# A change to a kernel

A Trainium2 kernel in Tile. Each change is traced through the code before it is run; then its result is given, and at the end why.

## The inputs

From the reference program:

~~~python
D_MODEL = 1024
BATCH = 1
SEQ = 256
DEPTH = 2
DN_HEADS = 8
DN_DK = 128
DN_DV = 128
DN_CONV = 4
DN_CHUNK = 64
SB_HEADS = 8
SB_DH = 64
SB_BLOCK = 128
D_FF = 3584
N_EXPERTS = 8
TOP_K = 2
MOE_BLOCK = 128
EPS = 1e-6
N_DENSE = (DEPTH + 1) // 2
N_MOE = DEPTH // 2
N_BRANCH = 2
DN_QK = DN_HEADS * DN_DK
DN_V = DN_HEADS * DN_DV
SB_W = SB_HEADS * SB_DH
_WIDTHS = (2 * DN_QK + DN_V, DN_V, DN_HEADS, DN_HEADS, SB_W, SB_W, SB_W, N_BRANCH * D_MODEL)
IN_COLS = sum(_WIDTHS)
SPLIT_AT = tuple(int(s) for s in np.cumsum(_WIDTHS)[:-1])
kernel_name = "hybrid_deltanet_stickbreaking_moe_adaln"
_drawn_inputs = setup_inputs
def setup_inputs(seed: int = 0) -> dict:
    key = jax.random.key(seed)
    ks = jax.random.split(key, 26)
    f32 = jnp.float32
    def nrm(k, shape, scale):
        return jax.random.normal(k, shape, f32) * scale
    L = DEPTH
    dt = jnp.exp(jax.random.uniform(ks[9], (L, DN_HEADS), f32, math.log(1e-3), math.log(1e-1)))
    return {
        "x": nrm(ks[0], (BATCH, SEQ, D_MODEL), 1.0),
        "c": nrm(ks[1], (BATCH, D_MODEL), 1.0),
        "ada_w": nrm(ks[2], (L, D_MODEL, 6 * D_MODEL), 0.5 * D_MODEL ** -0.5),
        "ada_b": nrm(ks[3], (L, 6 * D_MODEL), 0.02),
        "norm_mix": 1.0 + nrm(ks[4], (L, D_MODEL), 0.05),
        "norm_ffn": 1.0 + nrm(ks[5], (L, D_MODEL), 0.05),
        "w_in": nrm(ks[6], (L, D_MODEL, IN_COLS), D_MODEL ** -0.5),
        "conv_w": nrm(ks[7], (L, DN_CONV, 2 * DN_QK + DN_V), DN_CONV ** -0.5),
        "dn_a_log": jnp.log(jax.random.uniform(ks[8], (L, DN_HEADS), f32, 1.0, 16.0)),
        "dn_dt_bias": dt + jnp.log(-jnp.expm1(-dt)),
        "dn_out_norm": 1.0 + nrm(ks[10], (L, DN_DV), 0.05),
        "w_up_dn": nrm(ks[11], (L, DN_V, D_MODEL), DN_V ** -0.5),
        "w_up_sb": nrm(ks[12], (L, SB_W, D_MODEL), SB_W ** -0.5),
        "w_out": nrm(ks[13], (L, D_MODEL, D_MODEL), D_MODEL ** -0.5),
        "ffn_w1": nrm(ks[14], (N_DENSE, D_MODEL, D_FF), D_MODEL ** -0.5),
        "ffn_w3": nrm(ks[15], (N_DENSE, D_MODEL, D_FF), D_MODEL ** -0.5),
        "ffn_w2": nrm(ks[16], (N_DENSE, D_FF, D_MODEL), D_FF ** -0.5),
        "router_w": nrm(ks[17], (N_MOE, D_MODEL, N_EXPERTS), D_MODEL ** -0.5),
        "router_b": nrm(ks[18], (N_MOE, N_EXPERTS), 0.01),
        "moe_w1": nrm(ks[19], (N_MOE, N_EXPERTS, D_MODEL, D_FF), D_MODEL ** -0.5),
        "moe_w3": nrm(ks[20], (N_MOE, N_EXPERTS, D_MODEL, D_FF), D_MODEL ** -0.5),
        "moe_w2": nrm(ks[21], (N_MOE, N_EXPERTS, D_FF, D_MODEL), D_FF ** -0.5),
        "final_norm": 1.0 + nrm(ks[22], (D_MODEL,), 0.05),
    }
def setup_inputs(seed=0):
    import zlib
    import numpy as np
    out = dict(_drawn_inputs(seed))
    spreads = {}
    factors = {'norm_mix': 2.989, 'dn_out_norm': 5.083, 'router_b': 32.734, 'norm_ffn': 4.529}
    for name, (base, spread) in spreads.items():
        noise = np.random.default_rng([zlib.crc32(name.encode()), seed]).standard_normal(out[name].shape)
        drawn = base * np.exp(spread * noise) if base else spread * noise
        out[name] = __import__('jax').numpy.asarray(drawn.astype(out[name].dtype))
    for name, factor in factors.items():
        out[name] = (out[name] * factor).astype(out[name].dtype)
    return out
~~~

## The kernel

This version passes the check below. Parts that the changes do not touch are left out, as marked.

~~~python
from collections import deque
from contextlib import ExitStack, contextmanager
from itertools import chain
import numpy as np
import concourse.bass as bass
import concourse.tile as tile
from concourse import mybir
from concourse._compat import with_exitstack
F32 = mybir.dt.float32
F32R = mybir.dt.float32r
BF16 = mybir.dt.bfloat16
I32 = mybir.dt.int32
U32 = mybir.dt.uint32
AF = mybir.ActivationFunctionType
ALU = mybir.AluOpType
AX = mybir.AxisListType
P = 128
S = 256
D = 1024
KC = D // P
H = 8
HP = H // 2
CH = 64
NCH = S // CH
DEPTH = 2
DFF = 3584
NE = 8
SBH = 8
SBD = 64
EPS = 1e-6
NEG = -1e30
C_K, C_V, C_Z, C_BA, C_SQ, C_SK, C_SV, C_GD, C_GS = 1024, 2048, 3072, 4096, 4112, 4624, 5136, 5648, 6672
CST = {}
def constants():
    cols, at = [], 0
    def put(name, a):
        nonlocal at
        CST[name] = (at, at + a.shape[1])
        at += a.shape[1]
        cols.append(a.astype(np.float32))
    p = np.arange(P)[:, None]
    j = np.arange(P)[None, :]
    c = p % CH
    e = np.arange(CH)[None, :]
    put("ident", p == j)
    put("t64", c <= e)
    put("sl", e < c)
# ... lines 48 to 51 left out
    put("before", p < j)
    put("iota", np.broadcast_to(j, (P, P)))
    CST["kept"] = (0, at)
    tri = np.where(p < j, 0.0, NEG)
    put("mask", np.concatenate([tri, np.zeros((P, P)), tri], axis=1))
    return np.ascontiguousarray(np.concatenate(cols, axis=1))
_CST = constants()
@with_exitstack
def trunk_kernel(
    ctx: ExitStack,
    tc: tile.TileContext,
    x_in, c_in, ada_w, ada_b, norm_mix, norm_ffn, w_in, conv_w, dn_a_log, dn_dt_bias, dn_out_norm,
    w_up_dn, w_up_sb, w_out, ffn_w1, ffn_w3, ffn_w2, router_w, router_b, moe_w1, moe_w3, moe_w2,
    final_norm, cst_in, out, tap=lambda name, ap: None, stop=None,
):
    nc = tc.nc
    V, A, G, T = nc.vector, nc.scalar, nc.gpsimd, nc.tensor
    pc = ctx.enter_context(tc.tile_pool(name="pc", bufs=1))
    pw = ctx.enter_context(tc.tile_pool(name="pw", bufs=1))
    fixed = dict(raw=3, sm=28)
    phase_m = dict(hi=3, lo=3, r8=4, r4=2, f8=6, f4=6, t2=6, i2=5, s2=4)
    banks_m = dict(g=2, s=2, a=3, v=1)
    phase_f = dict(raw2=3, hi=6, lo=6, r8=2, f4=4, t2=4, t2r=4)
    phase_b = dict(raw2=2, hi=5, lo=5, r8=4, f8=1, f4=4, t2=5, t2r=4, xn=2, pe=4, pte=2)
    pools = dict(raw=pw, sm=pc)
    bufs = dict(fixed)
    uid = [0]
    def mk(tag, shape, dt=F32):
        uid[0] += 1
        import sys
        fr=sys._getframe(1)
        while fr.f_code.co_name in ('bank','sm'): fr=fr.f_back
        return pools[tag].tile(shape, dt, tag=tag, name=f"{tag}_{fr.f_code.co_name}{fr.f_lineno}_{uid[0]}", bufs=bufs[tag])
    @contextmanager
    def phase(name, tags, banks):
        with (
            tc.tile_pool(name=name, bufs=1) as pool,
            tc.tile_pool(name=name + "p", bufs=1, space=bass.MemoryType.PSUM) as pp,
        ):
            for t, n in tags.items():
                pools[t], bufs[t] = pool, n
            for t, n in banks.items():
                pools[t], bufs[t] = pp, n
            yield
        for t in tags:
            del pools[t]
    def bank(tag):
        return mk(tag, [P, 512])
    def sm(shape, dt=F32):
        n = int(np.prod(shape[1:]))
        t = mk("sm", [P, 16], dt)
        r = t[:, :n]
        if len(shape) == 3:
            r = r.rearrange("p (a b) -> p a b", b=shape[2])
        return r
    csil = pc.tile([P, KC], F32, tag="csil", name="csil")
    nc.scalar.dma_start(csil, c_in[0].rearrange("(k p) -> p k", p=P))
    A.activation(csil, csil, AF.Silu)
    kept = CST["kept"][1]
    cst = pc.tile([P, kept], F32, tag="cst", name="cst")
    nc.scalar.dma_start(cst, cst_in[:, 0:kept])
    C = {k: cst[:, a:b] for k, (a, b) in CST.items() if b <= kept}
    ident = C["ident"]
    ones = pc.tile([P, P], F32, tag="ones", name="ones")
    G.memset(ones, 1.0)
    identb = pc.tile([P, P], BF16, tag="identb", name="identb")
    maskb = pc.tile([P, 3 * P], BF16, tag="maskb", name="maskb")
    A.copy(identb, ident)
    x = pc.tile([P, 2, D], F32, tag="x", name="x")
    nc.scalar.dma_start(x, x_in[0].rearrange("(b p) d -> p b d", p=P))
    cols = [pc.tile([P, 80], F32, tag=f"cols{l}", name=f"cols{l}") for l in range(DEPTH)]
    convc = [pc.tile([P, 4, 24], F32, tag=f"conv{l}", name=f"conv{l}") for l in range(DEPTH)]
    hrow = pc.tile([P, 2, 2 * H], F32, tag="hrow", name="hrow")
# ... lines 125 to 138 left out
        ps = bank("a")
# ... lines 140 to 145 left out
    modc = [pc.tile([P, 48], F32, tag=f"mod{l}", name=f"mod{l}") for l in range(DEPTH)]
    def ada_unit(l, m, acc, q):
        raw = mk("raw", [P, 2048])
        rv = raw.rearrange("p (k n) -> p k n", n=D)
# ... lines 150 to 152 left out
        for k in range(2):
# ... lines 154 to 156 left out
            else:
                V.scalar_tensor_tensor(acc, rv[:, k, :], s, acc, ALU.mult, ALU.add)
    def ada_end(l, m, acc):
        ps = bank("a")
        for j in range(KC):
            T.matmul(ps[:, j : j + 1], acc[:, j * P : (j + 1) * P], ones[:, 0:1], start=True, stop=True)
        V.tensor_add(modc[l][:, m * KC : (m + 1) * KC], ps[:, 0:KC], cols[l][:, m * KC : (m + 1) * KC])
    ada_todo = []
    def ada_queue(l, mods):
        for m in mods:
            acc = []
            for q in range(4):
                def unit(l=l, m=m, q=q, acc=acc):
                    if q == 0:
                        acc.append(mk("f4", [P, D]))
                    ada_unit(l, m, acc[0], q)
                    if q == 3:
                        ada_end(l, m, acc[0])
                ada_todo.append(unit)
    def ada_tick(n=1):
        for _ in range(n):
            if ada_todo:
                ada_todo.pop(0)()
    awc = [pc.tile([P, 2, KC], F32, tag=f"aw{l}", name=f"aw{l}") for l in range(DEPTH)]
    def rsqrt(v, shape):
        n = int(np.prod(shape[1:]))
        y, a, b = sm([P, n]), sm([P, n]), sm([P, n])
        V.tensor_scalar(y.bitcast(I32), v.bitcast(I32), -0.5, 1597463007.0, ALU.mult, ALU.add)
        for _ in range(3):
            V.tensor_mul(a, y, y)
            V.scalar_tensor_tensor(b, a, -0.5, v, ALU.mult, ALU.mult)
            V.scalar_tensor_tensor(y, b, 1.5, y, ALU.add, ALU.mult)
        return y
    turn = [0]
    def load(src, kc, n):
        turn[0] += 1
        raw = mk("raw2" if "raw2" in pools and turn[0] % 2 else "raw", [P, 2048])
        rv = raw[:, : kc * n].rearrange("p (k n) -> p k n", n=n)
        nc.sync.dma_start(rv, src)
        return rv
    def split(part, kc, n):
        hi = mk("hi", [P, 1024], F32R)
        lo = mk("lo", [P, 1024], F32R)
        hv = hi[:, : kc * n].rearrange("p (k n) -> p k n", n=n)
        lv = lo[:, : kc * n].rearrange("p (k n) -> p k n", n=n)
        A.copy(hv, part)
        V.tensor_sub(lv, part, hv.bitcast(F32))
        return hv, lv
    pieces = deque()
    def fill(n):
        for _ in range(n):
            while pieces and next(pieces[0], pieces) is pieces:
                pieces.popleft()
    def drain(gens):
        for g in gens:
            for _ in g:
                pass
    def until(g):
        while g in pieces:
            fill(1)
    def gemm_t(src, kc, n, act, each):
        xh, xl = act
        rv = load(src.rearrange("(k p) n -> p k n", p=P), kc, n)
        for b0 in range(n // 256):
            ps = bank("g")
            pv = ps.rearrange("p (b t) -> p b t", t=S)
            for b in range(2):
                cb = 2 * b0 + b
                hv, lv = split(rv[:, :, cb * P : (cb + 1) * P], kc, P)
                for k in range(kc):
                    T.matmul(pv[:, b, :], hv[:, k, :], xh[:, k, :], start=(k == 0), stop=False)
                for k in range(kc):
                    T.matmul(pv[:, b, :], hv[:, k, :], xl[:, k, :], start=False, stop=False)
                for k in range(kc):
                    T.matmul(pv[:, b, :], lv[:, k, :], xh[:, k, :], start=False, stop=(k == kc - 1))
                if b == 0:
                    yield
            each(b0, pv)
            yield
    def gemm_n(src, act, each):
        xh, xl = act
        rv = load(src.rearrange("(k p) n -> p k n", p=P), KC, 256)
        parts = [split(rv[:, 4 * q : 4 * q + 4, :], 4, 256) for q in range(2)]
        ps = bank("g")
        pv = ps.rearrange("p (b t) -> p b t", t=256)
        for b in range(2):
            w = slice(b * P, (b + 1) * P)
            for q, (hv, lv) in enumerate(parts):
                for i in range(4):
                    k = 4 * q + i
                    T.matmul(pv[:, b, :], xh[:, k, w], hv[:, i, :], start=(k == 0), stop=False)
                    T.matmul(pv[:, b, :], xl[:, k, w], hv[:, i, :], start=False, stop=False)
                for i in range(4):
                    k = 4 * q + i
                    T.matmul(pv[:, b, :], xh[:, k, w], lv[:, i, :], start=False, stop=(k == KC - 1))
            if b == 0:
                yield
        each(pv)
        yield
    ssp = pc.tile([P, 2, 4], F32, tag="ssp", name="ssp")
    def sumsq(b, w, part):
        junk = mk("t2", [P, 512])[:, : w.stop - w.start]
        A.activation(junk, x[:, b, w], AF.Square, accum_out=ssp[:, b, part : part + 1])
    def inv_rms(parts):
        v = sm([P, 2])
        V.tensor_reduce(v, ssp[:, :, 0:parts], AX.X, ALU.add)
        V.tensor_scalar(v, v, 1.0 / D, EPS, ALU.mult, ALU.add)
        return rsqrt(v, [P, 2])
    def unit_rows(parts):
        r = inv_rms(parts)
        xn = []
        for b in range(2):
            t = mk("f4", [P, D])
            V.tensor_scalar(t, x[:, b, :], r[:, b : b + 1], None, ALU.mult)
            xn.append(t)
        return xn
    def normed(l, first, xn):
        m_sh, m_sc = (0, 1) if first else (3, 4)
        w0 = 48 if first else 56
        aw = awc[l][:, 0 if first else 1]
        V.scalar_tensor_tensor(
            aw, modc[l][:, m_sc * KC : (m_sc + 1) * KC], 1.0, cols[l][:, w0 : w0 + KC], ALU.add, ALU.mult
        )
        hh = mk("r8", [P, KC, S], F32R)
        hl = mk("r8", [P, KC, S], F32R)
        for g in range(KC // 2):
            ps = bank("a")
            pv = ps.rearrange("p (k t) -> p k t", t=S)
            for k in range(2):
                for b in range(2):
                    kc = 2 * g + k
                    T.transpose(pv[:, k, b * P : (b + 1) * P], xn[b][:, kc * P : (kc + 1) * P], ident)
            h32 = mk("t2", [P, 512]).rearrange("p (k t) -> p k t", t=S)
            affine(hh[:, 2 * g : 2 * g + 2, :], hl[:, 2 * g : 2 * g + 2, :], h32, pv, l, 0 if first else 1, m_sh, 2 * g)
        return hh, hl
    def affine(hi, lo, h32, pv, l, i, m_sh, kc0):
        for k in range(2):
            aw = awc[l][:, i, kc0 + k : kc0 + k + 1]
            sh = modc[l][:, m_sh * KC + kc0 + k : m_sh * KC + kc0 + k + 1]
            A.activation(hi[:, k, :], pv[:, k, :], AF.Identity, bias=sh, scale=aw)
            V.tensor_scalar(h32[:, k, :], pv[:, k, :], aw, sh, ALU.mult, ALU.add)
        V.tensor_sub(lo, h32, hi.bitcast(F32))
    def narrow_weights(src, n):
        raw = mk("t2", [P, 512])[:, : KC * n].rearrange("p (k n) -> p k n", n=n)
        nc.scalar.dma_start(raw, src.rearrange("(k p) n -> p k n", p=P))
        w = mk("hi", [P, 1024], F32R)
        G.memset(w.bitcast(F32), 0.0)
        wv = w.rearrange("p (k n) -> p k n", n=P)
        A.copy(wv[:, :, 0:n], raw)
        V.tensor_sub(wv[:, :, n : 2 * n], raw, wv[:, :, 0:n].bitcast(F32))
        return wv
    def narrow(wv, n, act):
        ps = bank("a")
        for i, part in enumerate(act):
            for k in range(KC):
                T.matmul(ps[:, 0:S], wv[:, k, :], part[:, k, :], start=(i == 0 and k == 0), stop=(i == 1 and k == KC - 1))
        t = mk("t2", [P, 512])
        A.copy(t[0 : 2 * n, 0:S], ps[0 : 2 * n, 0:S])
        ps = bank("a")
        for b in range(2):
            T.transpose(ps[:, 2 * n * b : 2 * n * (b + 1)], t[0 : 2 * n, b * P : (b + 1) * P], ident[0 : 2 * n, 0 : 2 * n])
        return ps[:, 0 : 4 * n].rearrange("p (b h n) -> p b n h", b=2, h=2)
    def gate_rows(l, m):
        gt = mk("f4", [P, D])
        for j in range(2):
            ps = bank("a")
            for i in range(4):
                kc = 4 * j + i
                dg = mk("t2", [P, 512])[:, :P]
                V.tensor_scalar(dg, ident, modc[l][:, m * KC + kc : m * KC + kc + 1], None, ALU.mult)
                T.matmul(ps[:, i * P : (i + 1) * P], ones, dg, start=True, stop=True)
            A.copy(gt[:, j * 512 : (j + 1) * 512], ps)
        return gt
    def mixer(l, act, wba):
        wl = w_in[l]
        ba = pc.tile([P, 2, 16], F32, tag="ba", name=f"ba{l}")
        V.tensor_reduce(ba, narrow(wba, 16, act), AX.X, ALU.add)
        bg = pc.tile([P, 2, 16], F32, tag="bg", name=f"bg{l}")
        e0, e1, e2 = sm([P, 2, H]), sm([P, 2, H]), sm([P, 2, H])
        A.activation(e0, ba[:, :, 0:H], AF.Exp, scale=-1.0)
        V.tensor_scalar(e0, e0, 1.0, None, ALU.add)
        V.reciprocal(bg[:, :, 0:H], e0)
        nega = sm([P, H])
        A.activation(nega, hrow[:, l, H : 2 * H], AF.Exp)
        V.tensor_tensor(e1, ba[:, :, H : 2 * H], hrow[:, l, 0:H].unsqueeze(1).broadcast_to([P, 2, H]), ALU.add)
        A.activation(e2, e1, AF.Abs)
        A.activation(e2, e2, AF.Exp, scale=-1.0)
        A.activation(e2, e2, AF.Ln, bias=1.0)
        V.scalar_tensor_tensor(e1, e1, 0.0, e2, ALU.max, ALU.add)
        V.scalar_tensor_tensor(
            bg[:, :, H : 2 * H], e1, -1.0, nega.unsqueeze(1).broadcast_to([P, 2, H]), ALU.mult, ALU.mult
        )
        hs = pc.tile([P, 6, HP, NCH], F32, tag="hs", name=f"hs{l}")
        pks = [bank("a")[:, 0:24].rearrange("p (k q n) -> p k q n", n=2, q=HP) for _ in range(2)]
        for n in range(NCH):
            pk = pks[n % 2]
            r = slice((n % 2) * CH, (n % 2) * CH + CH)
            for hp in range(2):
                o = slice(hp * CH, hp * CH + CH)
                bsl = bg[r, n // 2, hp : H : 2]
                gsl = bg[r, n // 2, H + hp : 2 * H : 2]
# ... lines 358 to 391 left out
        elast = pc.tile([P, NCH, H], F32, tag="elast", name=f"elast{l}")
# ... lines 393 to 395 left out
        A.activation(df, df, AF.Exp, scale=-1.0)
# ... lines 397 to 427 left out
        def natural(ct):
            ps = bank("v")
            pn = ps.rearrange("p (n d) -> p n d", d=P)
            for n in range(NCH):
                T.transpose(pn[:, n, :], ct[:, n].rearrange("p h c -> p (h c)"), ident)
            return pn
        def inv_norm(ct):
            sqr = mk("t2", [P, NCH, P])
            A.activation(sqr, ct.rearrange("p n h c -> p n (h c)"), AF.Square)
            ps = bank("s")
            for n in range(NCH):
                T.matmul(ps[:, n : n + 1], sqr[:, n, :], ones[:, 0:1], start=True, stop=True)
            v = sm([P, NCH])
            V.tensor_scalar(v, ps[:, 0:NCH], EPS, None, ALU.add)
            return rsqrt(v, [P, NCH])
# ... lines 443 to 452 left out
        def on_q(p, pv):
            ct = qT[:, p]
            conv(pv, 2 * p, ct)
            rq = inv_norm(ct)
            V.tensor_scalar(rqs[:, p], rq, float(P**-0.5), None, ALU.mult)
        def on_v(p, pv):
            ct = mk("t2", [P, NCH, 2, CH])
            conv(pv, 16 + 2 * p, ct)
            pn = natural(ct)
            V.tensor_tensor(vb[:, p], pn, beta[:, p].unsqueeze(2).broadcast_to([P, NCH, P]), ALU.mult)
# ... lines 463 to 465 left out
        def proj(base, u, each):
            yield from gemm_t(wl[:, base + 256 * u : base + 256 * u + 256], KC, 256, act, lambda _, pv: each(u, pv))
        def z_unit(u):
            yield from proj(C_Z, u, lambda u, pv: A.activation(zs[:, 2 * u : 2 * u + 2, :], pv, AF.Silu))
            ada_tick()
        def sq_unit(u):
            if u == 0:
                late["sqk"] = mk("f8", [P, 8, S])
            yield from proj(
                C_SQ, u,
                lambda u, pv: A.activation(late["sqk"][:, 2 * u : 2 * u + 2, :], pv, AF.Copy, scale=SBD**-0.5),
            )
        def sk_unit(u):
            yield from proj(C_SK, u, lambda u, pv: A.copy(late["sqk"][:, 4 + 2 * u : 6 + 2 * u, :], pv))
        def sv_unit(u):
            yield from gemm_n(wl[:, C_SV + 256 * u : C_SV + 256 * u + 256], act,
                              lambda pv: A.copy(sv[:, :, 256 * u : 256 * u + 256], pv))
# ... lines 483 to 489 left out
        def inner(f, src, dec, dst):
            pv = bank("a").rearrange("p (i e) -> p i e", e=CH)
            for i in range(8):
                q, n = 2 * f + i // NCH, i % NCH
                for hp in range(2):
                    o = slice(hp * CH, hp * CH + CH)
                    T.matmul(pv[o, i, :], kT[:, q, n, hp, :], src[:, q, n, hp, :], start=True, stop=True)
            V.tensor_tensor(dst[:, 8 * f : 8 * f + 8], pv, dec[:, 8 * f : 8 * f + 8], ALU.mult)
        def inner_q():
            for f in range(2):
                inner(f, qT, du, qk)
                for p in (2 * f, 2 * f + 1):
                    V.tensor_tensor(qT[:, p], qT[:, p], er[:, p], ALU.mult)
                    V.tensor_tensor(kn[:, p], kn[:, p], egl[:, p].unsqueeze(2).broadcast_to([P, NCH, P]), ALU.mult)
                yield
# ... lines 505 to 507 left out
        def blocks(lhsT, rhs):
            pv = bank("a").rearrange("p (i e) -> p i e", e=CH)
            for i in range(8):
                for hp in range(2):
                    o = slice(hp * CH, hp * CH + CH)
                    T.matmul(pv[o, i, :], lhsT[o, i, :], rhs[o, i, :], start=True, stop=True)
            return pv
# ... lines 515 to 589 left out
        def gs_unit(u):
            if u == 0:
                late["ms"] = mk("f8", [P, KC, S])
            yield from proj(
                C_GS, u, lambda u, pv: A.copy(late["ms"][:, 2 * u : 2 * u + 2, :], pv)
            )
            ada_tick()
        def gd_unit(u):
            if u == 0:
                late["gd"] = mk("f8", [P, KC, S])
            yield from proj(
                C_GD, u, lambda u, pv: A.activation(late["gd"][:, 2 * u : 2 * u + 2, :], pv, AF.Tanh, scale=0.5)
            )
            ada_tick()
        def up_sb_unit(u):
            def each(b0, pv):
                ms = late["ms"][:, 4 * u + 2 * b0 : 4 * u + 2 * b0 + 2, :]
                V.scalar_tensor_tensor(ms, ms, 1.0, pv, ALU.add, ALU.mult)
            yield from gemm_t(w_up_sb[l][:, 512 * u : 512 * u + 512], 4, 512, (oh, ol), each)
            ada_tick()
        def side():
            st, gs = stick(), chain.from_iterable(gs_unit(u) for u in range(4))
            for _ in st:
                yield
                if next(gs, gs) is not gs:
                    yield
            yield from gs
            for u in range(4):
                ms = late["ms"][:, 2 * u : 2 * u + 2, :]
                A.activation(ms, ms, AF.Tanh, scale=0.5)
# ... lines 620 to 624 left out
        for _ in range(6):
# ... lines 626 to 628 left out
        for _ in range(12):
# ... lines 630 to 641 left out
        for n in range(NCH):
# ... lines 643 to 669 left out
            for h in range(H):
                o = slice((h % 2) * CH, (h % 2) * CH + CH)
                T.matmul(po[o, h // 2, :], qT[:, h // 2, n, h % 2, :], st[:, h, :], start=True, stop=False)
                T.matmul(po[o, h // 2, :], qk[o, (h // 2) * NCH + n, :], vn[o, h // 2, :], start=False, stop=True)
            if n < NCH - 1:
                st = new
            sqr = mk("i2", [P, HP, P])
            A.activation(sqr, po, AF.Square)
            ss, v, s2 = sm([P, HP]), sm([P, HP]), sm([P, HP])
            V.tensor_reduce(ss, sqr, AX.X, ALU.add)
            V.tensor_mul(s2, rqs[:, :, n], rqs[:, :, n])
            V.scalar_tensor_tensor(v, ss, 1.0 / P, s2, ALU.mult, ALU.mult)
            V.tensor_scalar(v, v, EPS, None, ALU.add)
            rr = rsqrt(v, [P, HP])
            V.tensor_mul(rr, rr, rqs[:, :, n])
            on = mk("i2", [P, HP, P])
            V.tensor_tensor(on, po, rr.unsqueeze(2).broadcast_to([P, HP, P]), ALU.mult)
            fill(2)
            pT = bank("v")
            for q in range(HP):
                T.transpose(pT[:, q * P : (q + 1) * P], on[:, q, :], ident)
            of = mk("i2", [P, H, CH])
            V.scalar_tensor_tensor(
                of, pT.rearrange("p (h c) -> p h c", c=CH), cols[l][:, 64:65], zs[:, :, tw], ALU.mult, ALU.mult
            )
            A.copy(th[:, :, tw], of)
            V.tensor_sub(tl[:, :, tw], of, th[:, :, tw].bitcast(F32))
        tap(f"th{l}", th.bitcast(F32))
        fill(1000)
        drain([gd_unit(u) for u in range(4)])
        tap(f"osb{l}", oh.bitcast(F32))
        ms, gd = late["ms"], late["gd"]
        mh = mk("r8", [P, KC, S], F32R)
        ml = mk("r8", [P, KC, S], F32R)
        for u in range(4):
            def on_dn(_, pv, u=u):
                w = slice(2 * u, 2 * u + 2)
                V.scalar_tensor_tensor(gd[:, w, :], gd[:, w, :], 1.0, pv, ALU.add, ALU.mult)
                V.tensor_add(ms[:, w, :], ms[:, w, :], gd[:, w, :])
                A.activation(mh[:, w, :], ms[:, w, :], AF.Copy, scale=0.5)
                V.scalar_tensor_tensor(
                    ml[:, w, :], ms[:, w, :], 0.5, mh[:, w, :].bitcast(F32), ALU.mult, ALU.subtract
                )
            drain([gemm_t(w_up_dn[l][:, 256 * u : 256 * u + 256], KC, 256, (th, tl), on_dn)])
            ada_tick()
        tap(f"mh{l}", mh.bitcast(F32))
        gt = gate_rows(l, 2)
        for u in range(4):
            def on_out(pv, u=u):
                w = slice(256 * u, 256 * u + 256)
                t = mk("t2", [P, 2, 256])
                V.tensor_tensor(t, pv, gt[:, w].unsqueeze(1).broadcast_to([P, 2, 256]), ALU.mult)
                V.tensor_add(x[:, :, w], x[:, :, w], t)
                for b in range(2):
                    sumsq(b, w, u)
            drain([gemm_n(w_out[l][:, 256 * u : 256 * u + 256], (mh, ml), on_out)])
            ada_tick()
        tap(f"xm{l}", x)
    def ffn(l, j, act):
        gt = gate_rows(l, 5)
        acc = [[bank("a") for _ in range(2)] for _ in range(2)]
        NF = DFF // 256
        for f in range(NF):
            w = slice(256 * f, 256 * f + 256)
            sl = mk("t2", [P, 2, S])
            drain([gemm_t(ffn_w1[j][:, w], KC, 256, act, lambda _, pv: A.activation(sl, pv, AF.Silu))])
            gh = mk("t2r", [P, 512], F32R).rearrange("p (k t) -> p k t", t=S)
            gl = mk("t2r", [P, 512], F32R).rearrange("p (k t) -> p k t", t=S)
            def on3(_, pv):
                V.tensor_mul(sl, sl, pv)
                A.copy(gh, sl)
                V.tensor_sub(gl, sl, gh.bitcast(F32))
            drain([gemm_t(ffn_w3[j][:, w], KC, 256, act, on3)])
            rv = load(ffn_w2[j][w, :].rearrange("(k p) n -> p k n", p=P), 2, D)
            for k in range(2):
                hv, lv = split(rv[:, k : k + 1, :], 1, D)
                for b in range(2):
                    tw = slice(b * P, (b + 1) * P)
                    for nb in range(2):
                        nw = slice(512 * nb, 512 * nb + 512)
                        first, last = f == 0 and k == 0, f == NF - 1 and k == 1
                        T.matmul(acc[b][nb], gh[:, k, tw], hv[:, 0, nw], start=first, stop=False)
                        T.matmul(acc[b][nb], gh[:, k, tw], lv[:, 0, nw], start=False, stop=False)
                        T.matmul(acc[b][nb], gl[:, k, tw], hv[:, 0, nw], start=False, stop=last)
            ada_tick(2)
        for b in range(2):
            for nb in range(2):
                nw = slice(512 * nb, 512 * nb + 512)
                t = mk("t2", [P, 512])
                V.tensor_mul(t, acc[b][nb], gt[:, nw])
                V.tensor_add(x[:, b, nw], x[:, b, nw], t)
                sumsq(b, nw, nb)
        tap(f"xf{l}", x)
    def route(j, act, wr):
        rb = pc.tile([P, NE], F32, tag="rb", name="rb")
        nc.scalar.dma_start(rb, router_b[j : j + 1, :].partition_broadcast(P))
        rt = pc.tile([P, 6, 2, NE], F32, tag="rt", name="rt")
        lg, oa, wt, pos, tmp = (rt[:, i] for i in range(5))
        V.tensor_reduce(lg, narrow(wr, NE, act), AX.X, ALU.add)
        V.tensor_tensor(lg, lg, rb.unsqueeze(1).broadcast_to([P, 2, NE]), ALU.add)
        m8, i8 = sm([P, 2, NE]), sm([P, 2, NE], U32)
        for b in range(2):
            V.max(m8[:, b, :], lg[:, b, :])
            V.max_index(i8[:, b, :], m8[:, b, :], lg[:, b, :])
        top = sm([P, 2, 2])
        V.tensor_copy(top, i8[:, :, 0:2])
        wgt = sm([P, 2, 2])
        V.tensor_sub(wgt, m8[:, :, 0:2], m8[:, :, 0:1].broadcast_to([P, 2, 2]))
        A.activation(wgt, wgt, AF.Exp)
        den = sm([P, 2])
        V.tensor_reduce(den, wgt, AX.X, ALU.add)
        V.reciprocal(den, den)
        V.tensor_tensor(wgt, wgt, den.unsqueeze(2).broadcast_to([P, 2, 2]), ALU.mult)
        io = C["iota"][:, 0:NE]
        for b in range(2):
            V.tensor_scalar(oa[:, b, :], io, top[:, b, 0:1], None, ALU.is_equal)
            V.tensor_scalar(tmp[:, b, :], io, top[:, b, 1:2], None, ALU.is_equal)
            V.tensor_scalar(wt[:, b, :], oa[:, b, :], wgt[:, b, 0:1], None, ALU.mult)
            V.scalar_tensor_tensor(wt[:, b, :], tmp[:, b, :], wgt[:, b, 1:2], wt[:, b, :], ALU.mult, ALU.add)
        V.tensor_add(oa, oa, tmp)
        ps = bank("a")
        T.matmul(ps[:, 0:NE], C["before"], oa[:, 0, :], start=True, stop=True)
        T.matmul(ps[:, NE : 2 * NE], C["before"], oa[:, 1, :], start=True, stop=False)
        T.matmul(ps[:, NE : 2 * NE], ones, oa[:, 0, :], start=False, stop=True)
        V.tensor_copy(pos, ps[:, 0 : 2 * NE].rearrange("p (b n) -> p b n", n=NE))
        ps = bank("a")
        T.matmul(ps[:, 0:NE], ones, oa[:, 0, :], start=True, stop=False)
        T.matmul(ps[:, 0:NE], ones, oa[:, 1, :], start=False, stop=True)
        most = pc.tile([P, 1], F32, tag="most", name="most")
        mosti = pc.tile([P, 1], I32, tag="mosti", name="mosti")
        V.tensor_reduce(most, ps[:, 0:NE], AX.X, ALU.max)
        V.tensor_copy(mosti, most)
        return oa, wt, pos, mosti
    def experts(l, j, xnh, xnl, oa, wt, pos, fm, fresh):
        pes = {}
        def gather(e0):
            pe = mk("pe", [P, 2, 2, P], F32R)
            pes[e0 // 2] = pe
            for e in range(2):
                for b in range(2):
                    V.tensor_scalar(
                        pe[:, b, e, :], C["iota"], pos[:, b, e0 + e : e0 + e + 1], oa[:, b, e0 + e : e0 + e + 1],
                        ALU.is_equal, ALU.mult,
                    )
            gh = mk("r8", [P, KC, 2 * P], F32R)
            gl = mk("r8", [P, KC, 2 * P], F32R)
            for g in range(KC // 2):
                ps = bank("a")
                pv = ps.rearrange("p (k t) -> p k t", t=2 * P)
                for k in range(2):
                    kc = 2 * g + k
                    n = 0
                    for b in range(2):
                        for src in (xnh, xnl):
                            T.matmul(
                                pv[:, k, :], src[:, b, kc * P : (kc + 1) * P],
                                pe[:, b].rearrange("p e s -> p (e s)"),
                                start=(n == 0), stop=(n == 3),
                            )
# ... lines 829 to 831 left out
            return gh, gl
        def halves(src, kc, n):
            rv = load(src.rearrange("(k p) n -> p k n", p=P), kc, n)
            for i in range(2):
                yield split(rv[:, i * kc // 2 : (i + 1) * kc // 2, :], kc // 2, n)
# ... lines 837 to 847 left out
        NF = DFF // 512
        st = {}
        def begin(e):
            ps = bank("a")
            for b in range(2):
                T.matmul(
                    ps[:, S : S + 1], pes[e // 2][:, b, e % 2, :].bitcast(F32), wt[:, b, e : e + 1],
                    start=(b == 0), stop=(b == 1),
                )
            for b in range(2):
                T.transpose(ps[:, b * P : (b + 1) * P], pes[e // 2][:, b, e % 2, :].bitcast(F32), ident)
            pte = mk("pte", [P, S], F32R)
            A.copy(pte, ps[:, 0:S])
            ws = sm([P, 1])
            V.tensor_copy(ws, ps[:, S : S + 1])
            st[e] = (pte, ws, [bank("a"), bank("a")])
# ... lines 864 to 874 left out
        def turned(s1):
            pg = bank("a")
            for k in range(4):
                T.transpose(pg[:, k * P : (k + 1) * P], s1[:, k * P : (k + 1) * P], ident)
            gh = mk("t2r", [P, 512], F32R)
            gl = mk("t2r", [P, 512], F32R)
            A.copy(gh, pg)
            V.tensor_sub(gl, pg, gh.bitcast(F32))
            return gh, gl
        def down(e, f, gh, gl):
            ye = st[e][2]
            for u in range(2):
                r0 = 512 * f + 256 * u
                for i, (hv, lv) in enumerate(halves(moe_w2[j, e][r0 : r0 + 256, :], 2, D)):
                    kk = 2 * u + i
                    gs = slice(kk * P, (kk + 1) * P)
                    first, last = f == 0 and kk == 0, f == NF - 1 and kk == 3
                    for nb in range(2):
                        nw = slice(512 * nb, 512 * nb + 512)
                        T.matmul(ye[nb], gh[:, gs], hv[:, 0, nw], start=first, stop=False)
                        T.matmul(ye[nb], gl[:, gs], hv[:, 0, nw], start=False, stop=False)
                    for nb in range(2):
                        nw = slice(512 * nb, 512 * nb + 512)
                        T.matmul(ye[nb], gh[:, gs], lv[:, 0, nw], start=False, stop=last)
        def finish(e):
            pte, ws, ye = st.pop(e)
            yh = mk("f4", [P, D], F32R)
            yl = mk("f4", [P, D], F32R)
            for nb in range(2):
                nw = slice(512 * nb, 512 * nb + 512)
                A.activation(yh[:, nw], ye[nb], AF.Copy, scale=ws)
                V.scalar_tensor_tensor(yl[:, nw], ye[nb], ws, yh[:, nw].bitcast(F32), ALU.mult, ALU.subtract)
            for b in range(2):
                for nb in range(2):
                    nw = slice(512 * nb, 512 * nb + 512)
                    ps = bank("a")
                    T.matmul(ps, pte[:, b * P : (b + 1) * P], yh[:, nw], start=True, stop=False)
                    T.matmul(ps, pte[:, b * P : (b + 1) * P], yl[:, nw], start=False, stop=True)
                    if fresh and e == 0:
                        A.copy(fm[:, b, nw], ps)
                    else:
                        V.tensor_add(fm[:, b, nw], fm[:, b, nw], ps)
        gath = {0: gather(0)}
        late = None
        for e in range(NE):
            begin(e)
            for f in range(NF):
                h = hidden(e, f)
# ... lines 923 to 930 left out
                late = (e, f, s1)
                if e % 2 == 1 and f == 3 and e < NE - 1:
                    gath[(e + 1) // 2] = gather(e + 1)
        g = turned(late[2])
        down(late[0], late[1], *g)
        finish(late[0])
    def moe(l, j):
        wr = narrow_weights(router_w[j], NE)
        xn = unit_rows(4)
        act = normed(l, False, xn)
        xnh = mk("xn", [P, 2, D], F32R)
        xnl = mk("xn", [P, 2, D], F32R)
        for b in range(2):
            A.copy(xnh[:, b, :], xn[b])
            V.tensor_sub(xnl[:, b, :], xn[b], xnh[:, b, :].bitcast(F32))
        oa, wt, pos, most = route(j, act, wr)
        fm = mk("f8", [P, 2, D])
        experts(l, j, xnh, xnl, oa, wt, pos, fm, True)
        many = nc.values_load(most[0:1, 0:1], min_val=0, max_val=S)
        with tc.If(many > P):
            V.tensor_scalar(pos, pos, float(-P), None, ALU.add)
            experts(l, j, xnh, xnl, oa, wt, pos, fm, False)
        gt = gate_rows(l, 5)
        for b in range(2):
            t = mk("f4", [P, D])
            for h in range(2):
                w = slice(512 * h, 512 * h + 512)
                V.tensor_mul(t[:, w], fm[:, b, w], gt[:, w])
                V.tensor_add(x[:, b, w], x[:, b, w], t[:, w])
                sumsq(b, w, h)
    with phase("m0", phase_m, banks_m):
        setup(0)
        ada_queue(0, [1, 0])
        ada_tick(4)
        for b in range(2):
            for h in range(2):
                sumsq(b, slice(512 * h, 512 * h + 512), h)
        ada_tick(2)
        xn = unit_rows(2)
        ada_tick(2)
        wba = narrow_weights(w_in[0][:, C_BA : C_BA + 16], 16)
        act = normed(0, True, xn)
        tap("h0", act[0].bitcast(F32))
        setup(1)
        ada_queue(0, [2, 3, 4, 5])
        mixer(0, act, wba)
        ada_tick(99)
    with phase("f0", phase_f, dict(g=3, a=5)):
        ada_queue(1, range(6))
        ffn(0, 0, normed(0, False, unit_rows(4)))
        ada_tick(99)
    if stop == "l0":
        nc.sync.dma_start(out[0].rearrange("(b p) d -> p b d", p=P), x)
        return
    with phase("m1", phase_m, banks_m):
        wba = narrow_weights(w_in[1][:, C_BA : C_BA + 16], 16)
        mixer(1, normed(1, True, unit_rows(2)), wba)
    with phase("e1", phase_b, dict(g=2, a=6)):
        moe(1, 0)
        fn = mk("f4", [P, D])
        nc.scalar.dma_start(fn, final_norm.unsqueeze(0).partition_broadcast(P))
        r = inv_rms(2)
        for b in range(2):
            V.scalar_tensor_tensor(x[:, b, :], x[:, b, :], r[:, b : b + 1], fn, ALU.mult, ALU.mult)
            nc.sync.dma_start(out[0].rearrange("(b p) d -> p b d", p=P)[:, b, :], x[:, b, :])
_INS = [
    "x", "c", "ada_w", "ada_b", "norm_mix", "norm_ffn", "w_in", "conv_w", "dn_a_log", "dn_dt_bias", "dn_out_norm",
    "w_up_dn", "w_up_sb", "w_out", "ffn_w1", "ffn_w3", "ffn_w2", "router_w", "router_b", "moe_w1", "moe_w3",
    "moe_w2", "final_norm",
]
_OUTS = [((1, S, D), "float32")]
def kernel(**inputs):
# ... lines 1003 to 1006 left out
    for name in _INS:
        a = np.ascontiguousarray(inputs[name])
        arrays[f"in_{name}_dram"] = a
        args.append(nc.dram_tensor(f"in_{name}_dram", a.shape, mybir.dt.from_np(a.dtype), kind="ExternalInput").ap())
    arrays["in_cst_dram"] = _CST
    args.append(nc.dram_tensor("in_cst_dram", _CST.shape, F32, kind="ExternalInput").ap())
    for i, (shape, dtype) in enumerate(_OUTS):
        dt = mybir.dt.from_np(np.dtype(dtype))
        args.append(nc.dram_tensor(f"out_{i}_dram", shape, dt, kind="ExternalOutput").ap())
# ... lines 1016 to 1020 left out
~~~

## The check

Each version is built for the chip and then run in the instruction-level simulator with its race detector on. The run must end, and the outputs must be finite and agree with the reference within bounds. A version can fail by a data race, a semaphore race, a deadlock, NaN or inf, wrong values, a read of memory that it has not written, or a refusal by the build. The simulator fills memory that was never written with NaN and refuses most reads of bytes that still belong to an earlier tile. Tile gives a tile its slot at its first write; tiles of one tag take their slots in the order in which the code first writes them, while other ready work may be reordered; a deadlock over slots is found when the kernel is built.

## Change 1, to the kernel above

~~~diff
--- before.py
+++ after.py
@@ -68,12 +68,12 @@
     V, A, G, T = nc.vector, nc.scalar, nc.gpsimd, nc.tensor
     pc = ctx.enter_context(tc.tile_pool(name="pc", bufs=1))
     pw = ctx.enter_context(tc.tile_pool(name="pw", bufs=1))
-    fixed = dict(raw=3, sm=28)
-    phase_m = dict(hi=3, lo=3, r8=4, r4=2, f8=6, f4=6, t2=6, i2=5, s2=4)
+    fixed = dict(raw=3, hi=3, lo=3, sm=28)
+    phase_m = dict(r8=4, r4=2, f8=6, f4=6, t2=6, i2=5, s2=4)
     banks_m = dict(g=2, s=2, a=3, v=1)
-    phase_f = dict(raw2=3, hi=6, lo=6, r8=2, f4=4, t2=4, t2r=4)
-    phase_b = dict(raw2=2, hi=5, lo=5, r8=4, f8=1, f4=4, t2=5, t2r=4, xn=2, pe=4, pte=2)
-    pools = dict(raw=pw, sm=pc)
+    phase_f = dict(raw2=3, hi2=3, lo2=3, r8=2, f4=4, t2=4, t2r=4)
+    phase_b = dict(raw2=2, hi2=2, lo2=2, r8=4, f8=1, f4=4, t2=5, t2r=4, xn=2, pe=4, pte=2)
+    pools = dict(raw=pw, hi=pw, lo=pw, sm=pc)
     bufs = dict(fixed)
     uid = [0]
     def mk(tag, shape, dt=F32):
@@ -82,6 +82,12 @@
         fr=sys._getframe(1)
         while fr.f_code.co_name in ('bank','sm'): fr=fr.f_back
         return pools[tag].tile(shape, dt, tag=tag, name=f"{tag}_{fr.f_code.co_name}{fr.f_lineno}_{uid[0]}", bufs=bufs[tag])
+    turn = {}
+    def ring(kind):
+        own = bufs[kind + "2"] if kind + "2" in pools else 0
+        i = turn.get(kind, 0)
+        turn[kind] = (i + 1) % (bufs[kind] + own)
+        return kind if i < bufs[kind] else kind + "2"
     @contextmanager
     def phase(name, tags, banks):
         with (
@@ -92,6 +98,7 @@
                 pools[t], bufs[t] = pool, n
             for t, n in banks.items():
                 pools[t], bufs[t] = pp, n
+            turn.clear()
             yield
         for t in tags:
             del pools[t]
@@ -187,16 +194,14 @@
             V.scalar_tensor_tensor(b, a, -0.5, v, ALU.mult, ALU.mult)
             V.scalar_tensor_tensor(y, b, 1.5, y, ALU.add, ALU.mult)
         return y
-    turn = [0]
     def load(src, kc, n):
-        turn[0] += 1
-        raw = mk("raw2" if "raw2" in pools and turn[0] % 2 else "raw", [P, 2048])
+        raw = mk(ring("raw"), [P, 2048])
         rv = raw[:, : kc * n].rearrange("p (k n) -> p k n", n=n)
         nc.sync.dma_start(rv, src)
         return rv
     def split(part, kc, n):
-        hi = mk("hi", [P, 1024], F32R)
-        lo = mk("lo", [P, 1024], F32R)
+        hi = mk(ring("hi"), [P, 1024], F32R)
+        lo = mk(ring("lo"), [P, 1024], F32R)
         hv = hi[:, : kc * n].rearrange("p (k n) -> p k n", n=n)
         lv = lo[:, : kc * n].rearrange("p (k n) -> p k n", n=n)
         A.copy(hv, part)
@@ -258,10 +263,18 @@
         junk = mk("t2", [P, 512])[:, : w.stop - w.start]
         A.activation(junk, x[:, b, w], AF.Square, accum_out=ssp[:, b, part : part + 1])
     def inv_rms(parts):
-        v = sm([P, 2])
+        v, y, t, h = sm([P, 2]), sm([P, 2]), sm([P, 2]), sm([P, 2])
         V.tensor_reduce(v, ssp[:, :, 0:parts], AX.X, ALU.add)
         V.tensor_scalar(v, v, 1.0 / D, EPS, ALU.mult, ALU.add)
-        return rsqrt(v, [P, 2])
+        V.tensor_scalar(y.bitcast(I32), v.bitcast(I32), -0.5, 1597463007.0, ALU.mult, ALU.add)
+        V.tensor_scalar(h, v, -0.5, None, ALU.mult)
+        cols = [slice(b, b + 1) for b in range(2)]
+        for _ in range(3):
+            for c in cols:
+                V.scalar_tensor_tensor(t[:, c], y[:, c], h[:, c], y[:, c], ALU.mult, ALU.mult)
+            for c in cols:
+                V.scalar_tensor_tensor(y[:, c], t[:, c], 1.5, y[:, c], ALU.add, ALU.mult)
+        return y
     def unit_rows(parts):
         r = inv_rms(parts)
         xn = []
@@ -270,13 +283,16 @@
             V.tensor_scalar(t, x[:, b, :], r[:, b : b + 1], None, ALU.mult)
             xn.append(t)
         return xn
-    def normed(l, first, xn):
-        m_sh, m_sc = (0, 1) if first else (3, 4)
-        w0 = 48 if first else 56
+    def scales(l, first):
+        m_sc, w0 = (1, 48) if first else (4, 56)
         aw = awc[l][:, 0 if first else 1]
         V.scalar_tensor_tensor(
             aw, modc[l][:, m_sc * KC : (m_sc + 1) * KC], 1.0, cols[l][:, w0 : w0 + KC], ALU.add, ALU.mult
         )
+        return aw
+    def normed(l, first, xn):
+        scales(l, first)
+        m_sh = 0 if first else 3
         hh = mk("r8", [P, KC, S], F32R)
         hl = mk("r8", [P, KC, S], F32R)
         for g in range(KC // 2):
@@ -299,7 +315,7 @@
     def narrow_weights(src, n):
         raw = mk("t2", [P, 512])[:, : KC * n].rearrange("p (k n) -> p k n", n=n)
         nc.scalar.dma_start(raw, src.rearrange("(k p) n -> p k n", p=P))
-        w = mk("hi", [P, 1024], F32R)
+        w = mk(ring("hi"), [P, 1024], F32R)
         G.memset(w.bitcast(F32), 0.0)
         wv = w.rearrange("p (k n) -> p k n", n=P)
         A.copy(wv[:, :, 0:n], raw)
@@ -320,14 +336,15 @@
         gt = mk("f4", [P, D])
         for j in range(2):
             ps = bank("a")
-            for i in range(4):
-                kc = 4 * j + i
-                dg = mk("t2", [P, 512])[:, :P]
-                V.tensor_scalar(dg, ident, modc[l][:, m * KC + kc : m * KC + kc + 1], None, ALU.mult)
-                T.matmul(ps[:, i * P : (i + 1) * P], ones, dg, start=True, stop=True)
+            dg = mk("t2", [P, 4, P])
+            V.tensor_tensor(
+                dg, ident.unsqueeze(1).broadcast_to([P, 4, P]),
+                modc[l][:, m * KC + 4 * j : m * KC + 4 * j + 4].unsqueeze(2).broadcast_to([P, 4, P]), ALU.mult,
+            )
+            T.matmul(ps, ones, dg.rearrange("p k n -> p (k n)"), start=True, stop=True)
             A.copy(gt[:, j * 512 : (j + 1) * 512], ps)
         return gt
-    def mixer(l, act, wba):
+    def mixer(l, act, wba, router=None):
         wl = w_in[l]
         ba = pc.tile([P, 2, 16], F32, tag="ba", name=f"ba{l}")
         V.tensor_reduce(ba, narrow(wba, 16, act), AX.X, ALU.add)
@@ -695,6 +712,7 @@
             A.copy(th[:, :, tw], of)
             V.tensor_sub(tl[:, :, tw], of, th[:, :, tw].bitcast(F32))
         tap(f"th{l}", th.bitcast(F32))
+        gt = gate_rows(l, 2)
         fill(1000)
         drain([gd_unit(u) for u in range(4)])
         tap(f"osb{l}", oh.bitcast(F32))
@@ -713,7 +731,6 @@
             drain([gemm_t(w_up_dn[l][:, 256 * u : 256 * u + 256], KC, 256, (th, tl), on_dn)])
             ada_tick()
         tap(f"mh{l}", mh.bitcast(F32))
-        gt = gate_rows(l, 2)
         for u in range(4):
             def on_out(pv, u=u):
                 w = slice(256 * u, 256 * u + 256)
@@ -722,6 +739,10 @@
                 V.tensor_add(x[:, :, w], x[:, :, w], t)
                 for b in range(2):
                     sumsq(b, w, u)
+                if router:
+                    router.columns(u)
+            if router and u == 0:
+                router.begin()
             drain([gemm_n(w_out[l][:, 256 * u : 256 * u + 256], (mh, ml), on_out)])
             ada_tick()
         tap(f"xm{l}", x)
@@ -760,33 +781,65 @@
                 V.tensor_add(x[:, b, nw], x[:, b, nw], t)
                 sumsq(b, nw, nb)
         tap(f"xf{l}", x)
-    def route(j, act, wr):
-        rb = pc.tile([P, NE], F32, tag="rb", name="rb")
-        nc.scalar.dma_start(rb, router_b[j : j + 1, :].partition_broadcast(P))
-        rt = pc.tile([P, 6, 2, NE], F32, tag="rt", name="rt")
+    rb = pc.tile([P, NE], F32, tag="rb", name="rb")
+    rw = pc.tile([P, 2, KC, NE], F32, tag="rw", name="rw")
+    rt = pc.tile([P, 6, 2, NE], F32, tag="rt", name="rt")
+    class Router:
+        def __init__(self, l, j):
+            nc.scalar.dma_start(rb, router_b[j : j + 1, :].partition_broadcast(P))
+            nc.scalar.dma_start(rw[:, 0], router_w[j].rearrange("(k p) n -> p k n", p=P))
+            self.l = l
+        def begin(self):
+            aw = scales(self.l, False)
+            V.tensor_tensor(rw[:, 1], rw[:, 0], aw.unsqueeze(2).broadcast_to([P, KC, NE]), ALU.mult)
+            ps = bank("a")
+            for k in range(KC):
+                sh = modc[self.l][:, 3 * KC + k : 3 * KC + k + 1]
+                T.matmul(ps[0:NE, 0:1], rw[:, 0, k, :], sh, start=(k == 0), stop=(k == KC - 1))
+            c, dg = sm([P, 1]), sm([P, NE])
+            V.tensor_copy(c[0:NE], ps[0:NE, 0:1])
+            V.tensor_scalar(dg[0:NE], ident[0:NE, 0:NE], c[0:NE], None, ALU.mult)
+            ps = bank("a")
+            T.matmul(ps[:, 0:NE], ones[0:NE, :], dg[0:NE], start=True, stop=True)
+            V.tensor_add(rb, rb, ps[:, 0:NE])
+            self.acc = bank("s")
+        def columns(self, g):
+            ps = bank("a")
+            pv = ps.rearrange("p (k t) -> p k t", t=S)
+            for k in range(2):
+                kc = 2 * g + k
+                for b in range(2):
+                    T.transpose(pv[:, k, b * P : (b + 1) * P], x[:, b, kc * P : (kc + 1) * P], ident)
+            xt = mk("t2", [P, 512])
+            A.copy(xt, ps)
+            for k in range(2):
+                T.matmul(
+                    self.acc[0:NE, 0:S], rw[:, 1, 2 * g + k, :], xt[:, k * S : (k + 1) * S],
+                    start=(g == 0 and k == 0), stop=(g == KC // 2 - 1 and k == 1),
+                )
+        def end(self, r):
+            t = mk("t2", [P, 512])
+            A.copy(t[0:NE, 0:S], self.acc[0:NE, 0:S])
+            ps = bank("a")
+            for b in range(2):
+                T.transpose(ps[:, b * NE : (b + 1) * NE], t[0:NE, b * P : (b + 1) * P], ident[0:NE, 0:NE])
+            for b in range(2):
+                V.scalar_tensor_tensor(
+                    rt[:, 0, b], ps[:, b * NE : (b + 1) * NE], r[:, b : b + 1], rb, ALU.mult, ALU.add
+                )
+    def route():
         lg, oa, wt, pos, tmp = (rt[:, i] for i in range(5))
-        V.tensor_reduce(lg, narrow(wr, NE, act), AX.X, ALU.add)
-        V.tensor_tensor(lg, lg, rb.unsqueeze(1).broadcast_to([P, 2, NE]), ALU.add)
         m8, i8 = sm([P, 2, NE]), sm([P, 2, NE], U32)
         for b in range(2):
             V.max(m8[:, b, :], lg[:, b, :])
             V.max_index(i8[:, b, :], m8[:, b, :], lg[:, b, :])
         top = sm([P, 2, 2])
         V.tensor_copy(top, i8[:, :, 0:2])
-        wgt = sm([P, 2, 2])
-        V.tensor_sub(wgt, m8[:, :, 0:2], m8[:, :, 0:1].broadcast_to([P, 2, 2]))
-        A.activation(wgt, wgt, AF.Exp)
-        den = sm([P, 2])
-        V.tensor_reduce(den, wgt, AX.X, ALU.add)
-        V.reciprocal(den, den)
-        V.tensor_tensor(wgt, wgt, den.unsqueeze(2).broadcast_to([P, 2, 2]), ALU.mult)
-        io = C["iota"][:, 0:NE]
-        for b in range(2):
-            V.tensor_scalar(oa[:, b, :], io, top[:, b, 0:1], None, ALU.is_equal)
-            V.tensor_scalar(tmp[:, b, :], io, top[:, b, 1:2], None, ALU.is_equal)
-            V.tensor_scalar(wt[:, b, :], oa[:, b, :], wgt[:, b, 0:1], None, ALU.mult)
-            V.scalar_tensor_tensor(wt[:, b, :], tmp[:, b, :], wgt[:, b, 1:2], wt[:, b, :], ALU.mult, ALU.add)
-        V.tensor_add(oa, oa, tmp)
+        io = C["iota"][:, 0:NE].unsqueeze(1).broadcast_to([P, 2, NE])
+        eq = sm([P, 2, NE])
+        V.tensor_tensor(eq, io, top[:, :, 0:1].broadcast_to([P, 2, NE]), ALU.is_equal)
+        V.tensor_tensor(tmp, io, top[:, :, 1:2].broadcast_to([P, 2, NE]), ALU.is_equal)
+        V.tensor_add(oa, eq, tmp)
         ps = bank("a")
         T.matmul(ps[:, 0:NE], C["before"], oa[:, 0, :], start=True, stop=True)
         T.matmul(ps[:, NE : 2 * NE], C["before"], oa[:, 1, :], start=True, stop=False)
@@ -799,6 +852,16 @@
         mosti = pc.tile([P, 1], I32, tag="mosti", name="mosti")
         V.tensor_reduce(most, ps[:, 0:NE], AX.X, ALU.max)
         V.tensor_copy(mosti, most)
+        wgt = sm([P, 2, 2])
+        V.tensor_sub(wgt, m8[:, :, 0:2], m8[:, :, 0:1].broadcast_to([P, 2, 2]))
+        A.activation(wgt, wgt, AF.Exp)
+        den = sm([P, 2])
+        V.tensor_reduce(den, wgt, AX.X, ALU.add)
+        V.reciprocal(den, den)
+        V.tensor_tensor(wgt, wgt, den.unsqueeze(2).broadcast_to([P, 2, 2]), ALU.mult)
+        V.tensor_tensor(wt, eq, wgt[:, :, 0:1].broadcast_to([P, 2, NE]), ALU.mult)
+        V.tensor_tensor(tmp, tmp, wgt[:, :, 1:2].broadcast_to([P, 2, NE]), ALU.mult)
+        V.tensor_add(wt, wt, tmp)
         return oa, wt, pos, mosti
     def experts(l, j, xnh, xnl, oa, wt, pos, fm, fresh):
         pes = {}
@@ -934,23 +997,22 @@
         g = turned(late[2])
         down(late[0], late[1], *g)
         finish(late[0])
-    def moe(l, j):
-        wr = narrow_weights(router_w[j], NE)
-        xn = unit_rows(4)
-        act = normed(l, False, xn)
+    def moe(l, j, r):
+        oa, wt, pos, most = route()
         xnh = mk("xn", [P, 2, D], F32R)
         xnl = mk("xn", [P, 2, D], F32R)
         for b in range(2):
-            A.copy(xnh[:, b, :], xn[b])
-            V.tensor_sub(xnl[:, b, :], xn[b], xnh[:, b, :].bitcast(F32))
-        oa, wt, pos, most = route(j, act, wr)
+            A.activation(xnh[:, b, :], x[:, b, :], AF.Copy, scale=r[:, b : b + 1])
+            V.scalar_tensor_tensor(
+                xnl[:, b, :], x[:, b, :], r[:, b : b + 1], xnh[:, b, :].bitcast(F32), ALU.mult, ALU.subtract
+            )
+        gt = gate_rows(l, 5)
         fm = mk("f8", [P, 2, D])
         experts(l, j, xnh, xnl, oa, wt, pos, fm, True)
         many = nc.values_load(most[0:1, 0:1], min_val=0, max_val=S)
         with tc.If(many > P):
             V.tensor_scalar(pos, pos, float(-P), None, ALU.add)
             experts(l, j, xnh, xnl, oa, wt, pos, fm, False)
-        gt = gate_rows(l, 5)
         for b in range(2):
             t = mk("f4", [P, D])
             for h in range(2):
@@ -984,9 +1046,12 @@
         return
     with phase("m1", phase_m, banks_m):
         wba = narrow_weights(w_in[1][:, C_BA : C_BA + 16], 16)
-        mixer(1, normed(1, True, unit_rows(2)), wba)
+        router = Router(1, 0)
+        mixer(1, normed(1, True, unit_rows(2)), wba, router)
+        rms = inv_rms(4)
+        router.end(rms)
     with phase("e1", phase_b, dict(g=2, a=6)):
-        moe(1, 0)
+        moe(1, 0, rms)
         fn = mk("f4", [P, D])
         nc.scalar.dma_start(fn, final_norm.unsqueeze(0).partition_broadcast(P))
         r = inv_rms(2)
~~~

### Trace

1. Hunks in order.
 - Pool tables: `hi`/`lo` move to `pw` with 3 slots each; `hi2`/`lo2` join phases f and b.
 - `ring(kind)` picks a tag from a counter; `phase` clears it; `load`, `split` and `narrow_weights` use it.
 - `inv_rms` inlines the Newton steps per column, with `sm` tiles v, y, t, h.
 - `scales` is cut out of `normed`.
 - `gate_rows`: one [P,4,P] diagonal and one 512-column matmul per half.
 - `mixer` takes `router`; `gt` moves ahead of `fill(1000)`; `begin`/`columns` run around `w_out`.
 - `Router`: `rb`, `rw`, `rt` in `pc`, banks "a" and "s".
 - `route` is vectorised and reordered.
 - `moe` builds xnh/xnl from x and takes `gt` before `experts`.
 - Phases m1 and e1 pass `rms`.

2. Slots. Phase f: `hi` 3 + `hi2` 3 = 6, as before; the ring runs i = 0,1,2 → "hi", 3,4,5 → "hi2", 6 wraps to 0. Phase b: 3 + 2 = 5, as before. Phase m: own = 0, so always "hi", 3. `raw` does likewise: 3+3 and 3+2. `ada_unit` may take "raw" without moving the counter, but the counter selects only a tag, and Tile gives the slot, so a drift costs order and no bytes. `del pools[t]` removes "hi2" at phase exit, so `kind + "2" in pools` is false in m1. No stale pool is reached.

3. Space. Phase m keeps its total: hi/lo 24 KiB merely move to `pw`. Phases f and b also keep theirs. `rb` and `rt` already lived in `pc`. New is `rw`, 2·8·8·4 = 512 bytes per partition. Phase m's printed tags come near 190 KiB with `raw`, if s2 tiles are 2 KiB; `pc` adds roughly 17 KiB, but lines 48 to 51 and parts of setup and mixer are left out, so the total cannot be formed. Growth is 512 bytes; a small risk stays open.

4. `inv_rms`. h = -0.5v. The first op gives t = (y·h)·y = -0.5vy²; the second gives y = (t+1.5)·y. Trips 0, 1 and 2 are the same Newton step as in `rsqrt`. h[:, c] is a [P,1] pointer scalar. The name `cols` is local there, and `scales` still sees the outer list. Same values up to rounding.

5. `gate_rows`. dg[p,k,n] = ident[p,n]·modc[p,4j+k]; ones.T @ dg puts modc[n,4j+k] at column k·128+n. For j=1, k=3 that is chunk 7. The output is 512 fp32, exactly one bank, and dg is 2 KiB in a 2 KiB t2 slot. It closes.

6. Does the earlier `gt` in layer 0 read modc m=2 before it is written? The queue is [2,3,4,5], so m=2 is the first four units, with `ada_end` at the fourth. The four `z_unit`s tick once each. zs of all heads is read by `scalar_tensor_tensor(of, ...)` from chunk 0 on, so the four projections precede it, and later `fill(2)` calls resume whichever generator stands at its final yield; `gs_unit`s tick too. The setup of `pieces` is partly left out, but four ticks before the end of the loop follow from those reads. Layer 1's modc is complete after `ada_tick(99)` in f0.

7. Can `gt` deadlock on f4? In m there are six slots. After the chunk loop `qk` and similar tiles have no reader left, so a slot is released by earlier instructions. In e1 there are four slots: gt holds one for all experts, while `finish` takes yh and yl. Would a strict rotation return to gt's slot? The passing `ffn` answers: gt is held while six ada accumulators are first written in a four-slot f4, which only a free-pool choice permits. Three free slots serve yh and yl, and later t. After the `If`, gt is only read, like fm. No cycle.

8. Algebra of the router. The old logit is Σ(x·r·aw + sh)·W + rb. New: `rw[:,1]` = W·aw; acc = Σ x·W·aw; `end` computes acc·r + rb, with rb raised by Σ sh·W. `begin`: eight matmuls (start at k=0, stop at k=7) yield [8,1]; c goes on a diagonal [8,8]; ones[0:8].T @ dg yields c along columns on all partitions. It matches. modc uses 3·KC + k for the shift and `scales` uses m=4 with w0=56, as `normed(l, False)` did. `awc[1][:,1]` is also written here, before `gather` in e1 can need it.

9. `columns(u)`. It runs in `on_out` after `V.tensor_add(x[:, :, w]...)` for w = 256u..256u+255, which are chunks 2u and 2u+1, exactly those it transposes. u=0: chunks 0,1, start at k=0. u=2: chunks 4,5, no flags. u=3: chunks 6,7, stop at k=1. Does another start clear acc's bits? The Trainium skill's PSUM page says `first_mm` clears the whole bank over the written quadrants. acc holds its own "s" tile, and the transposes and gemms write "a" and "g" banks, so nothing else touches it. Between calls acc is only held; `end` reads it in m1, before the phase closes. Earlier "s" users such as `inv_norm` have readers before `begin`, and stick is drained by `fill(1000)`.

10. `end`. t[0:8, 0:256] is written from acc before two transposes read it; these fill ps columns 0..15. The `scalar_tensor_tensor` has one PSUM tensor, r as pointer and rb in SBUF, within the one-PSUM-input rule. rt[:,0] is lg in `route`, all 16 values written.

11. `route`. eq is the one-hot of top 1 and tmp of top 2; oa is their sum before the position matmuls. Afterwards wt = eq·w0 + tmp·w1. tmp is scaled only after oa has read it. eq fits 16 words. The old in-place oa sequence gives the same numbers.

12. Lifetime of rms. It is an `sm` tile in `pc`, 28 slots. After it come t and h, then route's six, while its last readers are the xnh/xnl lines; Tile holds the slot for them. ssp parts 0..3 come from `sumsq(b, w, u)` for all u before `inv_rms(4)`. xnh = x·r rounded and xnl = x·r − xnh equal the old pair up to rounding; Copy with a pointer scale has the form already in `finish`. x is rewritten only after the experts, and that write-after-read is tracked.

13. Selection sensitivity. Could the reassociated logits flip a top-2 choice? The products are now plain fp32 instead of two-part splits, so the error is near fp32 rounding; a flip needs a near-tie at that level. Unlikely.

14. Weighing. No step ends in a fault. Left over are the 512 bytes of step 3, the unseen f4 users and the rounding of step 13. The riskiest new access is the earlier `gate_rows(l, 2)` reading modc[0] m=2, closed by the four `z_unit` ticks that must precede the readers of zs; next is gt held through `experts`, closed by the pattern in `ffn`. The forecast is a pass.

Verdict before the run: it passes the check (chance of passing: 85 in 100).

### Result

The version deadlocked.

~~~text
DeadlockException: Deadlock detected!
Tile f4_finish964_4036_21345 (needed by I-20139, BassTileConditionalBlock from kernel.py::1013) is waiting for a slot of tag 'f4' of pool 'e1' (bufs=4); only 1 of that tag's slots is held (by f4_gate_rows336_1586_11405), but this control-flow block can't start until as many are free as its body uses.
If the tiles on a line above must be live at the same time, raise bufs= for their tag or give some of them another tag.
  line 1081, in kernel: with tile.TileContext(nc) as tc:
~~~

## Trying a fix

The message says that `f4_finish964_4036_21345`, in the body of the conditional block, waits for an `f4` slot of pool `e1`, where `bufs=4`. One slot is held by `f4_gate_rows336_1586_11405`, the `gt` of `moe`. The block starts only when as many slots are free as its body uses. The second `experts` call in `tc.If(many > P)` writes `yh` and `yl` for eight experts, 16 tiles in rotation, so it uses all four; three are free. The last slot is released only by reads of `gt` after the block. The change set this off by moving `gt = gate_rows(l, 5)` ahead of `experts`. Raising `f4` to 5 could let the rotation claim five. The early tile needs its own tag, which the body never takes. `fm` already lives so in `f8`.

~~~diff
--- before.py
+++ after.py
@@ -73,5 +73,5 @@
     banks_m = dict(g=2, s=2, a=3, v=1)
     phase_f = dict(raw2=3, hi2=3, lo2=3, r8=2, f4=4, t2=4, t2r=4)
-    phase_b = dict(raw2=2, hi2=2, lo2=2, r8=4, f8=1, f4=4, t2=5, t2r=4, xn=2, pe=4, pte=2)
+    phase_b = dict(raw2=2, hi2=2, lo2=2, r8=4, f8=1, f4=4, t2=5, t2r=4, xn=2, pe=4, pte=2, gate=1)
     pools = dict(raw=pw, hi=pw, lo=pw, sm=pc)
     bufs = dict(fixed)
@@ -333,6 +333,6 @@
             T.transpose(ps[:, 2 * n * b : 2 * n * (b + 1)], t[0 : 2 * n, b * P : (b + 1) * P], ident[0 : 2 * n, 0 : 2 * n])
         return ps[:, 0 : 4 * n].rearrange("p (b h n) -> p b n h", b=2, h=2)
-    def gate_rows(l, m):
-        gt = mk("f4", [P, D])
+    def gate_rows(l, m, tag="f4"):
+        gt = mk(tag, [P, D])
         for j in range(2):
             ps = bank("a")
@@ -1007,5 +1007,5 @@
                 xnl[:, b, :], x[:, b, :], r[:, b : b + 1], xnh[:, b, :].bitcast(F32), ALU.mult, ALU.subtract
             )
-        gt = gate_rows(l, 5)
+        gt = gate_rows(l, 5, "gate")
         fm = mk("f8", [P, 2, D])
         experts(l, j, xnh, xnl, oa, wt, pos, fm, True)
~~~

With `gt` under `gate`, no `f4` slot is held across the block, so all four can be free at its start. The new slot adds 4 KiB. Printed tags of phase b, with those in `pw`, rise from about 180 to 184 KiB, below the roughly 190 KiB of phase m, which the build seems to have accepted. A second blocked tag or a value fault in the new router may still show; `rms` has its last readers before the block. A pass is likely. Chance of passing: 88 in 100.

The patched version passed the check.

The run confirms that a separate slot for `gt` lets the build finish and the outputs agree; the patched version was not run on a chip. For the check, the patch cures the fault and adds no ordering. It gives up 4 KiB per partition in phase b and keeps the early `gt`. Moving the `gate_rows` call back behind the `If` is another place to mend. The roughly 190 KiB for phase m rests on left-out `r4` and `s2` shapes.

## Why change 1 failed

The rule that decides comes from the message: a conditional block can't start until as many slots of a tag are free as its body uses, here all four of `f4`. A tile that is first written before the block and last read after it keeps its slot throughout, and no release inside the body can make up for it. In the passing kernel `gt` was first written after the `If`, so no `f4` tile was live at the block's entry.

On a chip. The build stops while the instructions are being ordered, so no program exists and nothing reaches a chip.

The trace in hindsight. Step 7 went wrong. It asked about exactly this tile and closed with "Three free slots serve yh and yl, and later t. After the `If`, gt is only read, like fm. No cycle." It assumed that the second `experts` could start with three slots free. The comparison with `ffn` shows only that straight-line code can go on around a held tile; `ffn` has no conditional.

The comparison with `fm` also fails: `fm` has tag `f8`, which no printed line of `experts` requests, whereas `finish` requests `f4`. Listing the tags requested inside the `If` against the tiles live across it would have exposed `f4`.

Step 14 ranked "gt held through `experts`" second among the risks, but closed it with the same `ffn` pattern. Step 12 holds in that the last readers of `rms` are the xnh/xnl lines, before the conditional. Step 3's open space risk did not materialise, even with the 4 KiB that the patched version adds in phase b.

To carry over. When a tile's first write moves ahead of a `tc.If` and its last read stays behind it, check whether the body requests the same tag: the slots the body uses must be free at entry, so a held slot that straight-line code could rotate around can block the conditional.
